# A change to a kernel

A Trainium2 kernel in raw Bass. Each change is traced through the code before it is run; then its result is given, and at the end why.

## The inputs

From the reference program:

~~~python
D_MODEL = 1024
BATCH = 1
SEQ = 512
DEPTH = 2
CHUNK = 64
N_META = 16
D_FF = 2816
N_BRANCH = 3
BRANCH_W = 512
RW_HEADS = 8
RW_HEAD = 64
RW_LORA_W = 64
RW_LORA_A = 64
RW_LORA_G = 128
RW_COLS = 3 * BRANCH_W + RW_LORA_W + RW_LORA_A + RW_LORA_G
RW_GN_EPS = 64e-5
ML_HEADS = 4
ML_HEAD = 128
ML_CONV = 4
ML_CHUNK = 64
ML_COLS = 4 * BRANCH_W + 2 * ML_HEADS
DSA_HEADS = 8
DSA_HEAD = 64
DSA_LATENT = 128
IDX_HEADS = 8
IDX_HEAD = 64
TOPK_MAX = 256
QBLOCK = 128
DSA_COLS = BRANCH_W + DSA_LATENT + IDX_HEADS * IDX_HEAD + IDX_HEAD + IDX_HEADS
GATE_COLS = N_BRANCH * D_MODEL
N_IN = RW_COLS + ML_COLS + DSA_COLS + GATE_COLS
NORM_EPS = 1e-6
kernel_name = "hybrid_rwkv7_mlstm_dsa_macaron_encoder"
_drawn_inputs = setup_inputs
def setup_inputs(seed: int = 0) -> dict:
    key = jax.random.key(seed)
    ks = iter(jax.random.split(key, 32))
    f32 = jnp.float32
    def nrm(shape, scale):
        return jax.random.normal(next(ks), shape, f32) * scale
    return {
        "x": nrm((BATCH, SEQ, D_MODEL), 1.0),
        "meta_tokens": nrm((N_META, D_MODEL), 1.0),
        "norm_gain": 1.0 + nrm((DEPTH, 6, D_MODEL), 0.02),
        "ffn_w_in": nrm((DEPTH, 2, D_MODEL, 2 * D_FF), D_MODEL ** -0.5),
        "ffn_w_out": nrm((DEPTH, 2, D_FF, D_MODEL), D_FF ** -0.5),
        "w_in": nrm((DEPTH, D_MODEL, N_IN), D_MODEL ** -0.5),
        "rw_mu": jax.random.uniform(next(ks), (DEPTH, RW_COLS), f32),
        "rw_w0": jnp.linspace(-6.5, -1.5, BRANCH_W, dtype=f32) + nrm((DEPTH, BRANCH_W), 0.1),
        "rw_w_up": nrm((DEPTH, RW_LORA_W, BRANCH_W), RW_LORA_W ** -0.5),
        "rw_a0": nrm((DEPTH, BRANCH_W), 0.1),
        "rw_a_up": nrm((DEPTH, RW_LORA_A, BRANCH_W), RW_LORA_A ** -0.5),
        "rw_g_up": nrm((DEPTH, RW_LORA_G, BRANCH_W), RW_LORA_G ** -0.5),
        "rw_k_k": 0.85 + nrm((DEPTH, BRANCH_W), 0.02),
        "rw_k_a": 1.0 + nrm((DEPTH, BRANCH_W), 0.02),
        "rw_r_k": nrm((DEPTH, RW_HEADS, RW_HEAD), 0.1),
        "rw_gn_gain": 1.0 + nrm((DEPTH, BRANCH_W), 0.02),
        "rw_gn_bias": nrm((DEPTH, BRANCH_W), 0.02),
        "ml_conv_w": nrm((DEPTH, ML_CONV, 2 * BRANCH_W), ML_CONV ** -0.5),
        "ml_conv_b": nrm((DEPTH, 2 * BRANCH_W), 0.02),
        "ml_i_bias": nrm((DEPTH, ML_HEADS), 0.1),
        "ml_f_bias": jnp.linspace(3.0, 6.0, ML_HEADS, dtype=f32) + nrm((DEPTH, ML_HEADS), 0.1),
        "ml_norm_gain": 1.0 + nrm((DEPTH, BRANCH_W), 0.02),
        "dsa_kv_norm": 1.0 + nrm((DEPTH, DSA_LATENT), 0.02),
        "dsa_w_uk": nrm((DEPTH, DSA_HEADS, DSA_HEAD, DSA_LATENT), DSA_HEAD ** -0.5),
        "dsa_w_uv": nrm((DEPTH, DSA_HEADS, DSA_LATENT, DSA_HEAD), DSA_LATENT ** -0.5),
        "w_branch": nrm((DEPTH, N_BRANCH, BRANCH_W, D_MODEL), BRANCH_W ** -0.5),
        "w_out": nrm((DEPTH, D_MODEL, D_MODEL), D_MODEL ** -0.5),
    }
def setup_inputs(seed=0):
    import zlib
    import numpy as np
    out = dict(_drawn_inputs(seed))
    spreads = {}
    factors = {'rw_k_k': 3.073,
     'rw_gn_gain': 2.938,
     'ml_conv_b': 2.812,
     'ml_i_bias': 64.0,
     'ml_norm_gain': 2.836,
     'dsa_kv_norm': 3.766}
    for name, (base, spread) in spreads.items():
        noise = np.random.default_rng([zlib.crc32(name.encode()), seed]).standard_normal(out[name].shape)
        drawn = base * np.exp(spread * noise) if base else spread * noise
        out[name] = __import__('jax').numpy.asarray(drawn.astype(out[name].dtype))
    for name, factor in factors.items():
        out[name] = (out[name] * factor).astype(out[name].dtype)
    return out
~~~

## The kernel

This version passes the check below. Parts that the changes do not touch are left out, as marked.

~~~python
import math
from contextlib import ExitStack
import numpy as np
import concourse.bass as bass
from concourse import mybir
F32 = mybir.dt.float32
F32R = mybir.dt.float32r
ALU = mybir.AluOpType
ACT = mybir.ActivationFunctionType
AX = mybir.AxisListType.X
ds = bass.ds
P = 128
D_MODEL, SEQ, N_META, DEPTH, D_FF = 1024, 512, 16, 2, 2816
T = SEQ + N_META
H2 = T // 2
KD = D_MODEL // P
KF = D_FF // P
BW = 512
RW_COLS, ML_COLS = 1792, 2056
C_IG = RW_COLS + 2048
C_DSA = RW_COLS + ML_COLS
# ... lines 22 to 24 left out
EPS = 1e-6
# ... lines 26 to 33 left out
G_NORM, G_CONVW, G_CONVB, G_MU, G_W0, G_A0, G_KK, G_KA, G_RK, G_GG, G_GB, G_MLN, G_KVN = (
    0, 48, 80, 88, 102, 106, 110, 114, 118, 122, 126, 130, 134)
G_END = 135
# ... lines 37 to 40 left out
QT = [(0, N_META)] + [(N_META + P * j, P) for j in range(SEQ // P)]
ST_ = [(s, min(P, T - s)) for s in range(0, T, P)]
class Chain:
    def __init__(self, eng, s):
        self.eng, self.s, self.n, self.base = eng, s, 0, 0
# ... lines 46 to 50 left out
        self.start, self.per = self.n, per
# ... lines 52 to 56 left out
def build_program(nc, x, meta_tokens, norm_gain, ffn_w_in, ffn_w_out, w_in, rw_mu, rw_w0, rw_w_up,
# ... lines 58 to 61 left out
    with ctx:
# ... lines 63 to 67 left out
        def S(name):
            if name not in named:
                named[name] = sem(name)
            return named[name]
        def sb(stack, name, shape, dt=F32):
            names[name] = names.get(name, 0) + 1
            return stack.enter_context(nc.sbuf_tensor(f"{name}_{names[name]}", shape, dt))
        PS = ctx.enter_context(nc.psum_tensor("PS", [P, 8, 512], F32))
        h = sb(ctx, "h", [P, KD, T])
        fo = sb(ctx, "fo", [P, KD, T])
        uh = sb(ctx, "u_high", [P, KD, T], F32R)
        ul = sb(ctx, "u_low", [P, KD, T], F32R)
        ident = sb(ctx, "ident", [P, P])
# ... lines 81 to 86 left out
        prm = sb(ctx, "prm", [P, G_END])
        rs = sb(ctx, "rs", [P, T])
        dve_own, act_own, pool_own, pe_own = sem("dve_own"), sem("act_own"), sem("pool_own"), sem("pe_own")
        landed = [sem(f"weights_landed{i}") for i in range(4)]
# ... lines 91 to 97 left out
            return (sb(st, "W", [P, 2, units, P]), sb(st, "W_high", [P, 2, units, P], F32R),
                    sb(st, "W_low", [P, 2, units, P], F32R))
        def exact(dst, wh, wl, xh, xl, first, final):
            nc.tensor.matmul(dst, wh, xh, start=first, stop=False)
            nc.tensor.matmul(dst, wh, xl, start=False, stop=False)
            return nc.tensor.matmul(dst, wl, xh, start=False, stop=final)
# ... lines 104 to 113 left out
        def clear():
            with nc.Block() as block:
                @block.sync
                def _(sp):
                    numbers = [s.num for s in sems]
                    assert numbers == list(range(numbers[0], numbers[0] + len(numbers)))
                    sp.sem_clear(range(numbers[0], numbers[-1] + 1))
# ... lines 121 to 137 left out
        def halves(ap):
            return ap.rearrange("p (a n) -> p a n", a=2)
# ... lines 140 to 143 left out
                def _(sp):
                    sp.dma_start(xt[0:N_META, 0, :], meta_tokens).then_inc(loaded, 16)
                    for j in range(4):
                        sp.dma_start(xt[:, 1 + j, :], x[0, j * P:(j + 1) * P, :]).then_inc(loaded, 16)
# ... lines 148 to 192 left out
                def _(v):
                    for f in range(KD):
                        v.wait_ge(ev["pe_to_dve"], f + 1)
                        b = 2 * (f % 4)
                        nc.vector.tensor_copy(h[:, f, 0:400], PS[:, b, 0:400])
                        nc.vector.tensor_copy(h[:, f, 400:T], PS[:, b + 1, 0:T - 400]).then_inc(ev["dve_to_pe"], 1)
# ... lines 199 to 226 left out
                def _(pe):
                    pe.wait_ge(loaded, 13 * 16)
                    nc.tensor.transpose(PS[:, 0, 0:G_MU], pa[0:G_MU, :], ident[0:G_MU, 0:G_MU])
                    n = G_END - G_MU
                    nc.tensor.transpose(PS[:, 0, G_MU:G_END], pb[0:n, :], ident[0:n, 0:n]
                                        ).then_inc(ev["pe_to_dve"], 1)
                @block.vector
                def _(v):
                    v.wait_ge(ev["pe_to_dve"], 1)
                    nc.vector.tensor_copy(prm[:], PS[:, 0, 0:G_END]).then_inc(dve_own, 1)
# ... lines 237 to 242 left out
                self.diag = sb(st, "diag", [P, len(ST_), P])
# ... lines 244 to 355 left out
                def _(act):
                    norms.scalar(act)
                @block.tensor
                def _(pe):
                    norms.tensor(pe)
                @block.vector
                def _(v):
                    norms.vector(v)
                @block.gpsimd
                def _(g):
                    norms.gpsimd(g)
# ... lines 367 to 377 left out
                        sp.sem_inc(S("split"), 2)
# ... lines 379 to 385 left out
                    def _(g):
                        norms.gpsimd(g)
                        with g.Fori(0, NI) as i:
                            for s in range(4):
                                low_part(g, 4 * i + s, W, WH, WL, s % 2, KD)
# ... lines 391 to 436 left out
        def phase_ffn_out(hh, hl, l, which):
            with ExitStack() as st:
                KH = KF // 2
# ... lines 440 to 442 left out
                with nc.Block() as block:
                    @block.sync
                    def _(sp):
                        sp.sem_inc(S("split"), 2)
# ... lines 447 to 454 left out
                    def _(g):
                        with g.Fori(0, NI) as i:
                            for s in range(4):
                                low_part(g, 4 * i + s, W, WH, WL, s % 2, KH)
                    @block.scalar
                    def _(act):
                        with act.Fori(0, NI) as i:
                            for s in range(4):
                                high_part(act, 4 * i + s, 32 * i + 16 * (s // 2) + 16, W, WH, s % 2, KH)
                    @block.tensor
                    def _(pe):
                        pe.sem_inc(tile_done, 2)
                        pe.sem_inc(dve_evac, 2)
                        with pe.Fori(0, NI) as i:
                            for s in range(4):
# ... lines 470 to 472 left out
                                for k in range(KH):
                                    for a in range(2):
                                        half = slice(a * H2, (a + 1) * H2)
# ... lines 476 to 488 left out
        def phase_proj(pj, tok, w, xh, xl, l, c0, n, small_too, post=None, pre=None):
            with ExitStack() as st:
                W, WH, WL = weight_buffers(st, KD + 1)
                wv = w[ds(l, 1)].rearrange("a (k p) n -> p (a k) n", p=P)
# ... lines 493 to 498 left out
                with nc.Block() as block:
                    @block.sync
                    def _(sp):
                        sp.sem_inc(S("split"), 2)
# ... lines 503 to 540 left out
                    def _(pe):
# ... lines 542 to 545 left out
                        def tile(t, s, weights):
                            pe.wait_ge(S("split"), t + 3)
                            pe.wait_ge(dve_evac, t + 1)
                            for k in range(KD):
                                for a in range(2):
                                    half = slice(a * H2, (a + 1) * H2)
# ... lines 552 to 589 left out
        def phase_merge(y_of, mh, ml, l, st):
            acc = sb(st, "acc", [P, 3, T])
            gt = sb(st, "gt", [P, 3, T])
            W, WH, WL = weight_buffers(st, KD)
            WB = sb(st, "W_branch", [P, 2, 3 * BW // P, P])
            wv = w_in[ds(l, 1)].rearrange("a (k p) n -> p (a k) n", p=P)
            wb = w_branch[ds(l, 1)].rearrange("a g (k p) n -> p (a g k) n", p=P)
            NI = KD // 2
            with nc.Block() as block:
                @block.sync
                def _(sp):
                    sp.sem_inc(S("split"), 2)
# ... lines 602 to 614 left out
                def _(g):
                    with g.Fori(0, NI) as i:
                        for s in range(6):
                            low_part(g, 6 * i + s, W, WH, WL, s % 2, KD)
# ... lines 619 to 632 left out
                def _(pe):
# ... lines 634 to 636 left out
                    with pe.Fori(0, NI) as i:
                        for m in range(2):
                            for s in range(3):
# ... lines 640 to 644 left out
                                for k in range(KD):
                                    for a in range(2):
                                        half = slice(a * H2, (a + 1) * H2)
# ... lines 648 to 686 left out
        def phase_end(st):
            ot = sb(st, "ot", [P, 4, D_MODEL])
# ... lines 689 to 702 left out
                def _(v):
                    for n in range(8):
                        v.wait_ge(ev["pe_to_dve"], n + 1)
                        nc.vector.tensor_copy(ot[:, n // 2, (n % 2) * 512:(n % 2) * 512 + 512], PS[:, n % 4, :]
                                              ).then_inc(ev["dve_to_pe"], 1)
                @block.sync
                def _(sp):
                    for j in range(4):
                        sp.wait_ge(ev["dve_to_pe"], 2 * j + 2)
                        sp.dma_start(out[0, j * P:(j + 1) * P, :], ot[:, j, :]).then_inc(stored, 16)
                    sp.wait_ge(stored, 64)
        def phase_rwkv(pj, tok, y_of, l, st):
# ... lines 715 to 741 left out
                def _(sp):
                    for dst, src in ((lora[0:64], rw_w_up), (lora[64:P], rw_a_up), (gup[:], rw_g_up)):
                        sp.dma_start(dst, src[ds(l, 1)].rearrange("a k n -> (a k) n")).then_inc(loaded, 16)
# ... lines 745 to 797 left out
                def _(g):
                    g.wait_ge(S("decays"), 1)
                    g.wait_ge(S("r_mixed"), 1)
                    g.tensor_tensor(r_, r_, s2[:], ALU.mult).then_inc(S("r_scaled"), 1)
# ... lines 802 to 868 left out
            flat = lambda t: t.rearrange("p a n -> p (a n)")
# ... lines 870 to 1057 left out
            with nc.Block() as block:
# ... lines 1059 to 1095 left out
                def _(act):
                    act.wait_ge(S("centred"), 1)
                    nc.scalar.activation(s3[:], y, ACT.Square).then_inc(S("y_squares"), 1)
                    act.wait_ge(S("var_recip"), 1)
                    nc.scalar.activation(rq[:], rq[:], ACT.Sqrt).then_inc(S("var_rsqrt"), 1)
                @block.tensor
                def _(pe):
# ... lines 1103 to 1113 left out
                        pe.wait_ge(S("var_wide"), m + 1)
                        token_spread(lambda j: wide[:, m, j], m).then_inc(S("var_spread"), 1)
                    pe.wait_ge(S("bonus_terms"), 1)
                    pe.wait_ge(S("scaled_out"), 1)
# ... lines 1118 to 1145 stand in the diff
                    for b in range(2):
                        sp.dma_start(wuk[64 * b:64 * b + 64],
# ... lines 1148 to 1155 stand in the diff
                                                start=True, stop=True)
# ... lines 1157 to 1296 stand in the diff
                    assert TOPK == 16 * H
                    def scores(j):
                        n, nk = QT[j][1], sum(QT[j])
                        for hd in range(H):
                            s, q = (j - 1) * H + hd, hd % 2
                            v.wait_ge(S("relu"), s + 1)
                            if hd == 0:
                                own(nc.vector.tensor_scalar(score[0:n, 0:nk], relu[0:n, q, 0:nk], wi[0:n, j, hd:hd + 1],
                                                            None, ALU.mult))
                            else:
                                own(nc.vector.scalar_tensor_tensor(
                                    out=score[0:n, 0:nk], in0=relu[0:n, q, 0:nk], scalar=wi[0:n, j, hd:hd + 1],
                                    in1=score[0:n, 0:nk], op0=ALU.mult, op1=ALU.add))
                            v.sem_inc(S("scored"), 1)
                        own(nc.vector.memset(score[0:64, nk - 64:nk], FILL))
                    def select(j):
# ... lines 1313 to 1347 stand in the diff
                            nk1 = sum(QT[j + 1])
                            b1 = bias[:, (j + 1) % 2]
# ... lines 1350 to 1358 stand in the diff
            NS = len(ST_)
            cv = sb(st, "cv", [P, 8, T])
            vt = sb(st, "vt", [P, NS, BW])
            gi, gf, bsum, msum, tmp4, one4, zer4 = (sb(st, n, [4, T]) for n in (
# ... lines 1363 to 1371 left out
            flat = lambda b: PS[:, b:b + 2].rearrange("p a n -> p (a n)")
            hy = y_of[1]
            def spans(j0):
                return ((j0, 512), (512, T)) if j0 < 512 else ((512, T),)
            with nc.Block() as block:
                @block.sync
                def _(sp):
                    for c, src in enumerate((ml_i_bias, ml_f_bias)):
                        sp.dma_start(ibf[:, c:c + 1], src[ds(l, 1)].rearrange("a h -> h a")).then_inc(loaded, 16)
# ... lines 1381 to 1440 left out
                def _(act):
# ... lines 1442 to 1447 left out
                    for j, (t0, n) in enumerate(ST_):
                        act.wait_ge(S("v_turned"), j + 1)
                        nc.scalar.activation(vt[0:n, j], PS[0:n, 4 + j % 2, :], ACT.Copy).then_inc(S("v_out"), 1)
# ... lines 1451 to 1457 left out
            with nc.Block() as block:
# ... lines 1459 to 1504 left out
                def _(v):
# ... lines 1506 to 1509 left out
                    v.wait_ge(S("spread_out"), H)
                    def decay(e):
# ... lines 1512 to 1515 left out
                        nc.vector.tensor_scalar(dd[0:n, e % 2, s0:T], nmb[0:n, hd, s0:T], at[0:n, i, hd:hd + 1], 0.0,
                                                ALU.add, ALU.min).then_inc(S("decay_log"), 1)
# ... lines 1518 to 1554 left out
                def _(act):
# ... lines 1556 to 1559 left out
                    def sums_out(hd):
                        act.wait_ge(S("summed"), NS * (hd + 1))
                        nc.scalar.activation(hy[:, hd], flat(4)[:, 0:T], ACT.Copy).then_inc(S("sums_out"), 1)
# ... lines 1563 to 1570 left out
                    act.wait_ge(S("sums_out"), H)
                    nc.scalar.activation(hq[:], hy, ACT.Square).then_inc(S("h_squares"), 1)
# ... lines 1573 to 1587 left out
        with nc.Fori(0, DEPTH) as l:
            run(phase_params, l)
            def ffn(which, post):
                with ExitStack() as st:
                    hh = sb(st, "hidden_high", [P, KF, T], F32R)
                    hl = sb(st, "hidden_low", [P, KF, T], F32R)
                    phase_ffn_in(hh, hl, l, which, post, G_NORM + KD * 4 * which)
                    phase_ffn_out(hh, hl, l, which)
            ffn(0, None)
            with ExitStack() as outer:
# ... lines 1598 to 1615 stand in the diff
                mh = sb(outer, "mixed_high", [P, KD, T], F32R)
                ml = sb(outer, "mixed_low", [P, KD, T], F32R)
                with ExitStack() as st:
                    phase_merge(y_of, mh, ml, l, st)
                clear()
                phase_proj(fo, None, w_out, mh, ml, l, 0, KD, False)
            ffn(1, (G_NORM + 3 * KD, 1.0))
# ... lines 1623 to 1640 left out
~~~

## The check

Each version is built for the chip and then run in the instruction-level simulator with its race detector on. The run must end, and the outputs must be finite and agree with the reference within bounds. A version can fail by a data race, a semaphore race, a deadlock, NaN or inf, wrong values, a read of memory that it has not written, or a refusal by the build. The simulator fills memory that was never written with NaN and refuses most reads of bytes that still belong to an earlier tile. The race detector takes semaphore waits and drains, with what follows from them, as order. Queue order serves between TensorE's matmuls and transposes, except in the row-tile case below; on another engine it does not order a compute instruction's write after an earlier compute instruction's read, whatever the distance. It also counts as data races, when nothing orders them, two engines on one PSUM bank and 32-partition quadrant, reads included; two matmuls from different row tiles of one tiling mode into one bank and quadrant; and two Pool instructions in which different Q7 cores both read or both write the same 16 partitions, the cores being counted from each operand's start partition. A wait on an engine's compute instruction covers its earlier compute instructions. Most reads of SBUF or PSUM bytes last written under another tensor's name are refused, padding included.

## Change 1, to the kernel above

~~~diff
--- before.py
+++ after.py
@@ -1118,28 +1118,91 @@
                     sums(lambda m: s2[:, m], lambda m: half_ones[:], "sum_bonus")
                     pe.wait_ge(S("sum_bonus_out"), 1)
                     sums(lambda m: pj[:, T_G], lambda m: gup[:, m * P:(m + 1) * P], "gates")
-        def phase_dsa(pj, tok, y_of, l, st):
+        class Dense:
+            UK, RING = 4, 3
+            def __init__(self, st, wv, c0, tiles, dst, bank):
+                self.W = sb(st, "dW", [P, self.RING, self.UK, P])
+                self.WH = sb(st, "dW_high", [P, self.RING, self.UK, P], F32R)
+                self.WL = sb(st, "dW_low", [P, self.RING, self.UK, P], F32R)
+                self.wv, self.c0, self.tiles, self.dst, self.bank = wv, c0, tiles, dst, bank
+                self.units = tiles * KD // self.UK
+                self.per = KD // self.UK
+                self.given, self.split, self.emptied = 0, 0, 0
+            def load(self, sp, u):
+                r, k0, c = u % self.RING, u % self.per * self.UK, self.c0 + u // self.per * P
+                if u >= self.RING:
+                    sp.wait_ge(S("d_split"), u - self.RING + 1)
+                sp.dma_start(self.W[:, r], self.wv[:, k0:k0 + self.UK, c:c + P]).then_inc(landed[r], 16)
+            def high(self, act, u):
+                r = u % self.RING
+                act.wait_ge(landed[r], 16 * (u // self.RING) + 16)
+                if u >= self.RING:
+                    act.wait_ge(S("d_unit"), u - self.RING + 1)
+                nc.scalar.activation(self.WH[:, r], self.W[:, r], ACT.Copy).then_inc(S("d_high"), 1)
+            def low(self, g, u):
+                r = u % self.RING
+                g.wait_ge(S("d_high"), u + 1)
+                g.tensor_tensor(self.WL[:, r], self.W[:, r], self.WH[:, r].bitcast(F32), ALU.subtract
+                                ).then_inc(S("d_split"), 1)
+            def blocks(self, pe, n):
+                for i in range(self.given, self.given + n):
+                    u, k, r = i // self.UK, i % KD, i // self.UK % self.RING
+                    if i % self.UK == 0:
+                        pe.wait_ge(S("d_split"), u + 1)
+                    if k == 0 and i:
+                        pe.wait_ge(S("d_out"), i // KD)
+                    for a in range(2):
+                        half = slice(a * H2, (a + 1) * H2)
+                        last = exact(PS[:, self.bank + a, 0:H2], self.WH[:, r, i % self.UK], self.WL[:, r, i % self.UK],
+                                     uh[:, k, half], ul[:, k, half], k == 0, k == KD - 1)
+                    if i % self.UK == self.UK - 1:
+                        last.then_inc(S("d_unit"), 1)
+                self.given += n
+            def after(self, act, given):
+                while KD * (self.emptied + 1) <= given:
+                    t = self.emptied
+                    act.wait_ge(S("d_unit"), self.per * (t + 1))
+                    nc.scalar.activation(halves(self.dst[:, t]), PS[:, self.bank:self.bank + 2, 0:H2], ACT.Copy
+                                         ).then_inc(S("d_out"), 1)
+                    self.emptied += 1
+                while self.split < min(self.units, given // self.UK + self.RING):
+                    self.high(act, self.split)
+                    self.split += 1
+        def phase_dsa(pj, tok, pj_ml, y_of, l, st):
             H = 8
             Q0, CKV, QI, KI = 0, 4, 5, 9
             qlat = sb(st, "qlat", [P, H, T])
             wuk = sb(st, "wuk", [P, 4, P])
             wuv = sb(st, "wuv", [P, H, 64])
-            sq = sb(st, "dsa_sq", [P, T])
             ckv_tok = sb(st, "ckv_tok", [P, 5, P])
             wi = sb(st, "wi", [P, 5, H])
             relu = sb(st, "relu", [P, 2, T])
             score = sb(st, "score", [P, T])
             best = sb(st, "best", [P, 8])
             bias = sb(st, "bias", [P, 2, T])
-            lg = sb(st, "lg", [P, 2, T])
+            lg = sb(st, "lg", [P, 3, T])
             pt = sb(st, "pt", [P, 2, 5, P])
             ot = sb(st, "ot_dsa", [P, H, P])
-            stat = sb(st, "stat", [P, 2, 4])
+            diag = sb(st, "diag_dsa", [P, 2, P])
+            stat = sb(st, "stat", [P, 3, 4])
+            sq = lg[:, 2]
             flat = lambda b: PS[:, b:b + 2].rearrange("p a n -> p (a n)")
             ckv = pj[:, CKV]
             NQ = len(QT)
+            dense = Dense(st, w_in[ds(l, 1)].rearrange("a (k p) n -> p (a k) n", p=P), RW_COLS, 16, pj_ml, 6)
+            START = (8, 4, 4)
+            TWO, THREE = ((2, 2), (2, 2)), ((1, 2), (1, 2), (1, 1))
+            PER_STEP = (TWO + THREE + TWO + TWO + THREE + TWO + TWO) * 2 + ((0, 0),) * H
+            share = lambda e: PER_STEP[e]
+            given_after = [sum(START) + sum(sum(share(i)) for i in range(e + 1)) for e in range(NQ * H)]
+            assert given_after[-1] == 16 * KD
             def spans(nk):
                 return ((0, min(nk, 512)),) + (((512, nk),) if nk > 512 else ())
+            def meta(j):
+                return PS[0:N_META, 6, 0:P] if j == NQ - 1 else PS[0:N_META, 4, 3 * P:4 * P]
+            def ahead(j, hd):
+                return ("logits", j, hd) if hd < H else ("index", j + 1, hd - H) if j + 2 < NQ else (
+                    "logits", j + 1, hd - H) if j + 1 < NQ else None
             with nc.Block() as block:
                 @block.sync
                 def _(sp):
@@ -1148,8 +1211,71 @@
                                      dsa_w_uk[ds(l, 1)].rearrange("o (a b) d c -> b d (o a) c", b=2)[b]
                                      ).then_inc(loaded, 16)
                     sp.dma_start(wuv[:], dsa_w_uv[ds(l, 1)].rearrange("o h c d -> c (o h) d")).then_inc(loaded, 16)
+                    for u in range(dense.units):
+                        dense.load(sp, u)
+                @block.gpsimd
+                def _(g):
+                    for u in range(dense.units):
+                        dense.low(g, u)
                 @block.tensor
                 def _(pe):
+                    def index(j, hd):
+                        t0, n = QT[j + 1]
+                        s, b, q = j * H + hd, 64 * (hd % 2), hd % 2
+                        if hd >= 2:
+                            pe.wait_ge(S("relu"), s - 1)
+                        elif j:
+                            pe.wait_ge(S("logits_out"), (j - 1) * H + 7 + hd)
+                        for k0, k1 in spans(t0 + n):
+                            last = nc.tensor.matmul(flat(2 * q)[0:n, k0:k1], pj[b:b + 64, QI + hd // 2, t0:t0 + n],
+                                                    pj[b:b + 64, KI, k0:k1], start=True, stop=True)
+                        last.then_inc(S("index"), 1)
+                    def logits(j, hd):
+                        t0, n = QT[j]
+                        e, q = j * H + hd, hd % 2
+                        if hd < 2 and j + 1 < NQ:
+                            pe.wait_ge(S("relu"), j * H + 7 + hd)
+                        elif e >= 2:
+                            pe.wait_ge(S("logits_out"), e - 1)
+                        for k0, k1 in spans(t0 + n):
+                            last = nc.tensor.matmul(flat(2 * q)[0:n, k0:k1], qlat[:, hd, t0:t0 + n],
+                                                    pj[:, CKV, k0:k1], start=True, stop=True)
+                        last.then_inc(S("logits"), 1)
+                    def turn(j, hd):
+                        n = QT[j][1]
+                        e = j * H + hd
+                        pe.wait_ge(S("diagonal"), e + 1)
+                        if e >= 1:
+                            pe.wait_ge(S("probs_turned_out"), e)
+                        if hd == 0 and j:
+                            pe.wait_ge(S("y"), j)
+                        if hd == 0 and j == NQ - 1:
+                            pe.wait_ge(S("d_out"), dense.tiles)
+                        for m in range(j + 1):
+                            k0, kn = QT[m]
+                            dst = meta(j)[:, 0:n] if m == 0 else PS[0:kn, 4, (m - 1) * P:(m - 1) * P + n]
+                            last = nc.tensor.matmul(dst, lg[0:n, e % 3, k0:k0 + kn], diag[0:n, e % 2, 0:n],
+                                                    start=True, stop=True)
+                        last.then_inc(S("probs_turned"), 1)
+                    def values(j, hd):
+                        n = QT[j][1]
+                        e = j * H + hd
+                        pe.wait_ge(S("probs_turned_out"), e + 1)
+                        if e >= 1:
+                            pe.wait_ge(S("value"), e)
+                        for m in range(j + 1):
+                            k0, kn = QT[m]
+                            last = nc.tensor.matmul(PS[:, 5, 0:n], ckv_tok[0:kn, m], pt[0:kn, e % 2, m, 0:n],
+                                                    start=m == 0, stop=m == j)
+                        last.then_inc(S("value_made"), 1)
+                    def outputs(j):
+                        n = QT[j][1]
+                        pe.wait_ge(S("value"), (j + 1) * H)
+                        for hd in range(H):
+                            b = 64 * (hd % 2)
+                            last = nc.tensor.matmul(PS[b:b + 64, 4, (hd // 2) * P:(hd // 2) * P + n], wuv[:, hd],
+                                                    ot[:, hd, 0:n], start=True, stop=True)
+                        last.then_inc(S("y_made"), 1)
                     pe.wait_ge(S("ckv_squares"), 1)
                     for a in range(2):
                         last = nc.tensor.matmul(PS[:, a, 0:H2], ones[:], sq[:, a * H2:(a + 1) * H2],
@@ -1157,140 +1283,130 @@
                     last.then_inc(S("ckv_sum"), 1)
                     pe.wait_ge(loaded, 48)
                     for hd in range(H):
-                        b, m = 64 * (hd % 2), hd % 3 + 1
-                        if hd >= 3:
-                            pe.wait_ge(S("qlat"), hd - 2)
+                        b, m = 64 * (hd % 2), hd % 2 + 1
+                        if hd >= 2:
+                            pe.wait_ge(S("qlat"), hd - 1)
                         for a in range(2):
                             last = nc.tensor.matmul(PS[:, 2 * m + a, 0:H2], wuk[b:b + 64, hd // 2],
                                                     pj[b:b + 64, Q0 + hd // 2, a * H2:(a + 1) * H2],
                                                     start=True, stop=True)
                         last.then_inc(S("qlat_made"), 1)
+                    dense.blocks(pe, START[0])
                     pe.wait_ge(S("ckv"), 1)
                     for j, (t0, n) in enumerate(QT):
                         last = nc.tensor.transpose(PS[0:n, j // 4, (j % 4) * P:(j % 4 + 1) * P],
                                                    pj[:, CKV, t0:t0 + n], ident[:])
                     last.then_inc(S("ckv_turned"), 1)
+                    pe.wait_ge(S("qlat"), H)
+                    pe.wait_ge(S("ckv_turned_out"), 1)
+                    index(0, 0)
+                    index(0, 1)
+                    dense.blocks(pe, START[1])
+                    for j, (t0, n) in enumerate(QT):
+                        if j + 1 < NQ:
+                            index(j, 2)
+                            index(j, 3)
+                            if j:
+                                values(j - 1, H - 1)
+                            else:
+                                dense.blocks(pe, START[2])
+                            index(j, 4)
+                            index(j, 5)
+                            if j:
+                                outputs(j - 1)
+                            index(j, 6)
+                            index(j, 7)
+                            logits(j, 0)
+                            logits(j, 1)
+                        else:
+                            values(j - 1, H - 1)
+                            outputs(j - 1)
+                        for hd in range(H):
+                            before, between = share(j * H + hd)
+                            what = ahead(j, hd + 2)
+                            if what:
+                                (logits if what[0] == "logits" else index)(*what[1:])
+                            dense.blocks(pe, before)
+                            turn(j, hd)
+                            dense.blocks(pe, between)
+                            if hd:
+                                values(j, hd - 1)
+                    values(NQ - 1, H - 1)
+                    outputs(NQ - 1)
                 @block.scalar
                 def _(act):
-                    nc.scalar.activation(sq[:], ckv, ACT.Square).then_inc(S("ckv_squares"), 1)
+                    def relus(j, hd):
+                        s, q = j * H + hd, hd % 2
+                        n1, nk1 = QT[j + 1][1], sum(QT[j + 1])
+                        act.wait_ge(S("index"), s + 1)
+                        if s >= 2:
+                            act.wait_ge(S("scored"), s - 1)
+                        nc.scalar.activation(relu[0:n1, q, 0:nk1], flat(2 * q)[0:n1, 0:nk1], ACT.Relu
+                                             ).then_inc(S("relu"), 1)
+                    def exponentials(j, hd):
+                        n, nk = QT[j][1], sum(QT[j])
+                        q = (j * H + hd) % 3
+                        act.wait_ge(S("max"), j * H + hd + 1)
+                        nc.scalar.activation(lg[0:n, q, 0:nk], lg[0:n, q, 0:nk], ACT.Exp,
+                                             bias=stat[0:n, q, 1:2], accum_out=stat[0:n, q, 2:3]
+                                             ).then_inc(S("exp"), 1)
+                    def turned_out(j, hd):
+                        n = QT[j][1]
+                        e = j * H + hd
+                        q = e % 2
+                        act.wait_ge(S("probs_turned"), e + 1)
+                        if e >= 2:
+                            act.wait_ge(S("value_made"), e - 1)
+                        if j:
+                            nc.scalar.activation(pt[:, q, 1:j + 1, 0:n], PS[:, 4, 0:j * P].rearrange(
+                                "p (m n) -> p m n", n=P)[:, :, 0:n], ACT.Copy)
+                        nc.scalar.activation(pt[0:N_META, q, 0, 0:n], meta(j)[:, 0:n], ACT.Copy
+                                             ).then_inc(S("probs_turned_out"), 1)
+                    def value_out(j, hd):
+                        n = QT[j][1]
+                        e = j * H + hd
+                        act.wait_ge(S("value_made"), e + 1)
+                        if j and hd == 0:
+                            act.wait_ge(S("y_made"), j)
+                        nc.scalar.activation(ot[:, hd, 0:n], PS[:, 5, 0:n], ACT.Copy).then_inc(S("value"), 1)
+                    nc.scalar.activation(sq, ckv, ACT.Square).then_inc(S("ckv_squares"), 1)
                     act.wait_ge(S("ckv_recip"), 1)
                     nc.scalar.activation(rs[:], rs[:], ACT.Sqrt).then_inc(S("ckv_rsqrt"), 1)
                     for hd in range(H):
                         act.wait_ge(S("qlat_made"), hd + 1)
-                        m = hd % 3 + 1
+                        m = hd % 2 + 1
                         nc.scalar.activation(halves(qlat[:, hd]), PS[:, 2 * m:2 * m + 2, 0:H2], ACT.Copy,
                                              scale=0.125).then_inc(S("qlat"), 1)
-                @block.vector
-                def _(v):
-                    own = Chain(v, dve_own)
-                    v.wait_ge(S("ckv_sum"), 1)
-                    own(nc.vector.tensor_scalar(halves(rs[:]), PS[:, 0:2, 0:H2], 1.0 / P, EPS, ALU.mult, ALU.add))
-                    nc.vector.reciprocal(rs[:], rs[:]).then_inc(S("ckv_recip"), 1)
-                    v.wait_ge(S("ckv_rsqrt"), 1)
-                    nc.vector.scalar_tensor_tensor(out=ckv, in0=ckv, scalar=prm[:, G_KVN:G_KVN + 1], in1=rs[:],
-                                                   op0=ALU.mult, op1=ALU.mult).then_inc(S("ckv"), 1)
+                        if hd == 3:
+                            dense.after(act, 0)
+                    dense.after(act, START[0])
                     for j, (t0, n) in enumerate(QT):
-                        nc.vector.tensor_scalar(wi[0:n, j], tok[0:n, j, 0:H], 512.0 ** -0.5, None, ALU.mult)
-                    v.wait_ge(S("ckv_turned"), 1)
-                    for j, (t0, n) in enumerate(QT):
-                        nc.vector.tensor_copy(ckv_tok[0:n, j], PS[0:n, j // 4, (j % 4) * P:(j % 4 + 1) * P])
-            clear()
-            with nc.Block() as block:
-                @block.tensor
-                def _(pe):
-                    def index(j):
-                        t0, n = QT[j]
+                        if j + 1 < NQ:
+                            if j == 0:
+                                relus(0, 0)
+                                relus(0, 1)
+                                dense.after(act, START[0] + START[1])
+                            relus(j, 2)
+                            relus(j, 3)
+                            if j:
+                                value_out(j - 1, H - 1)
+                            else:
+                                dense.after(act, sum(START))
+                            for hd in range(4, H):
+                                relus(j, hd)
+                        else:
+                            value_out(j - 1, H - 1)
+                        exponentials(j, 0)
                         for hd in range(H):
-                            s, b, q = (j - 1) * H + hd, 64 * (hd % 2), hd % 2
-                            if s >= 2:
-                                pe.wait_ge(S("relu"), s - 1)
-                            if hd < 2 and j > 1:
-                                pe.wait_ge(S("logits_out"), (j - 1) * H)
-                            for k0, k1 in spans(t0 + n):
-                                last = nc.tensor.matmul(flat(2 * q)[0:n, k0:k1], pj[b:b + 64, QI + hd // 2, t0:t0 + n],
-                                                        pj[b:b + 64, KI, k0:k1], start=True, stop=True)
-                            last.then_inc(S("index"), 1)
-                    for j, (t0, n) in enumerate(QT):
-                        nk = t0 + n
-                        if j + 1 < NQ:
-                            index(j + 1)
-                        def logits(hd):
-                            e, q = j * H + hd, hd % 2
-                            if j + 1 < NQ and hd < 2:
-                                pe.wait_ge(S("relu"), (j + 1) * H)
-                            if e >= 2:
-                                pe.wait_ge(S("logits_out"), e - 1)
-                            for k0, k1 in spans(nk):
-                                last = nc.tensor.matmul(flat(2 * q)[0:n, k0:k1], qlat[:, hd, t0:t0 + n],
-                                                        pj[:, CKV, k0:k1], start=True, stop=True)
-                            last.then_inc(S("logits"), 1)
-                        def values(hd):
-                            e, q = j * H + hd, hd % 2
-                            pe.wait_ge(S("probs"), e + 1)
-                            if e >= 1:
-                                pe.wait_ge(S("probs_turned_out"), e)
-                            for m in range(j + 1):
-                                k0, kn = QT[m]
-                                dst = PS[0:kn, 5, 0:n] if m == 0 else PS[0:kn, 4, (m - 1) * P:(m - 1) * P + n]
-                                last = nc.tensor.transpose(dst, lg[0:n, q, k0:k0 + kn], ident[0:n, 0:n])
-                            last.then_inc(S("probs_turned"), 1)
-                            pe.wait_ge(S("probs_turned_out"), e + 1)
-                            if e >= 1:
-                                pe.wait_ge(S("value"), e)
-                            for m in range(j + 1):
-                                k0, kn = QT[m]
-                                last = nc.tensor.matmul(PS[:, 6, 0:n], ckv_tok[0:kn, m], pt[0:kn, q, m, 0:n],
-                                                        start=m == 0, stop=m == j)
-                            last.then_inc(S("value_made"), 1)
-                        logits(0)
-                        logits(1)
-                        for hd in range(H):
-                            if hd + 2 < H:
-                                logits(hd + 2)
-                            values(hd)
-                        pe.wait_ge(S("value"), (j + 1) * H)
-                        if j:
-                            pe.wait_ge(S("y"), j)
-                        for hd in range(H):
-                            b = 64 * (hd % 2)
-                            last = nc.tensor.matmul(PS[b:b + 64, 7, (hd // 2) * P:(hd // 2) * P + n], wuv[:, hd],
-                                                    ot[:, hd, 0:n], start=True, stop=True)
-                        last.then_inc(S("y_made"), 1)
-                @block.scalar
-                def _(act):
-                    for j, (t0, n) in enumerate(QT):
-                        nk = t0 + n
-                        for hd in range(H if j + 1 < NQ else 0):
-                            s, q = j * H + hd, hd % 2
-                            n1, nk1 = QT[j + 1][1], QT[j + 1][0] + QT[j + 1][1]
-                            act.wait_ge(S("index"), s + 1)
-                            if s >= 2:
-                                act.wait_ge(S("scored"), s - 1)
-                            nc.scalar.activation(relu[0:n1, q, 0:nk1], flat(2 * q)[0:n1, 0:nk1], ACT.Relu
-                                                 ).then_inc(S("relu"), 1)
-                        def exponentials(hd):
-                            q = hd % 2
-                            act.wait_ge(S("max"), j * H + hd + 1)
-                            nc.scalar.activation(lg[0:n, q, 0:nk], lg[0:n, q, 0:nk], ACT.Exp,
-                                                 bias=stat[0:n, q, 1:2], accum_out=stat[0:n, q, 2:3]
-                                                 ).then_inc(S("exp"), 1)
-                        exponentials(0)
-                        for hd in range(H):
-                            e, q = j * H + hd, hd % 2
                             if hd + 1 < H:
-                                exponentials(hd + 1)
-                            act.wait_ge(S("probs_turned"), e + 1)
-                            if e >= 2:
-                                act.wait_ge(S("value_made"), e - 1)
-                            if j:
-                                nc.scalar.activation(pt[:, q, 1:j + 1, 0:n], PS[:, 4, 0:j * P].rearrange(
-                                    "p (m n) -> p m n", n=P)[:, :, 0:n], ACT.Copy)
-                            nc.scalar.activation(pt[0:N_META, q, 0, 0:n], PS[0:N_META, 5, 0:n], ACT.Copy
-                                                 ).then_inc(S("probs_turned_out"), 1)
-                            act.wait_ge(S("value_made"), e + 1)
-                            if j and hd == 0:
-                                act.wait_ge(S("y_made"), j)
-                            nc.scalar.activation(ot[:, hd, 0:n], PS[:, 6, 0:n], ACT.Copy).then_inc(S("value"), 1)
+                                exponentials(j, hd + 1)
+                            turned_out(j, hd)
+                            dense.after(act, given_after[j * H + hd])
+                            if hd:
+                                value_out(j, hd - 1)
+                            if hd >= 6 and j + 2 < NQ:
+                                relus(j + 1, hd - 6)
+                    value_out(NQ - 1, H - 1)
                 @block.vector
                 def _(v):
                     own = Chain(v, dve_own)
@@ -1313,35 +1429,58 @@
                         n, nk = QT[j][1], sum(QT[j])
                         own(nc.vector.max(best[0:n], score[0:n, 0:nk]))
                         own(nc.vector.match_replace(score[0:n, 0:nk], best[0:n], score[0:n, 0:nk], TAKEN))
+                    def outputs_out(j):
+                        t0, n = QT[j]
+                        v.wait_ge(S("y_made"), j + 1)
+                        nc.vector.tensor_copy(y_of[2][:, :, t0:t0 + n], PS[:, 4].rearrange(
+                            "p (a n) -> p a n", n=P)[:, :, 0:n]).then_inc(S("y"), 1)
+                    v.wait_ge(S("ckv_sum"), 1)
+                    own(nc.vector.tensor_scalar(halves(rs[:]), PS[:, 0:2, 0:H2], 1.0 / P, EPS, ALU.mult, ALU.add))
+                    nc.vector.reciprocal(rs[:], rs[:]).then_inc(S("ckv_recip"), 1)
+                    v.wait_ge(S("ckv_rsqrt"), 1)
+                    nc.vector.scalar_tensor_tensor(out=ckv, in0=ckv, scalar=prm[:, G_KVN:G_KVN + 1], in1=rs[:],
+                                                   op0=ALU.mult, op1=ALU.mult).then_inc(S("ckv"), 1)
+                    for j, (t0, n) in enumerate(QT):
+                        own(nc.vector.tensor_scalar(wi[0:n, j], tok[0:n, j, 0:H], 512.0 ** -0.5, None, ALU.mult))
                     own(nc.vector.memset(bias[:, 0, 0:N_META], 0.0))
+                    v.wait_ge(S("ckv_turned"), 1)
+                    for j, (t0, n) in enumerate(QT):
+                        own(nc.vector.tensor_copy(ckv_tok[0:n, j], PS[0:n, j // 4, (j % 4) * P:(j % 4 + 1) * P]))
+                    v.sem_inc(S("ckv_turned_out"), 1)
                     for j, (t0, n) in enumerate(QT):
                         nk = t0 + n
                         more = j + 1 < NQ
                         if more:
                             scores(j + 1)
+                        if j:
+                            outputs_out(j - 1)
                         def maxima(hd):
-                            e, q = j * H + hd, hd % 2
+                            e = j * H + hd
+                            q = e % 3
                             v.wait_ge(S("logits"), e + 1)
-                            if e >= 2:
-                                v.wait_ge(S("probs_turned"), e - 1)
+                            if e >= 3:
+                                v.wait_ge(S("probs_turned"), e - 2)
                             own(nc.vector.tensor_tensor_reduce(
-                                out=lg[0:n, q, 0:nk], in0=flat(2 * q)[0:n, 0:nk], in1=bias[0:n, j % 2, 0:nk],
+                                out=lg[0:n, q, 0:nk], in0=flat(2 * (hd % 2))[0:n, 0:nk], in1=bias[0:n, j % 2, 0:nk],
                                 scale=1.0, scalar=TAKEN, op0=ALU.add, op1=ALU.max, accum_out=stat[0:n, q, 0:1]))
                             v.sem_inc(S("logits_out"), 1)
                             own(nc.vector.tensor_scalar(stat[0:n, q, 1:2], stat[0:n, q, 0:1], -1.0, None, ALU.mult))
                             v.sem_inc(S("max"), 1)
                         maxima(0)
+                        maxima(1)
                         for hd in range(H):
-                            e, q = j * H + hd, hd % 2
-                            if hd + 1 < H:
-                                maxima(hd + 1)
+                            e = j * H + hd
+                            q = e % 3
                             if more:
                                 select(j + 1)
                             v.wait_ge(S("exp"), e + 1)
                             own(nc.vector.reciprocal(stat[0:n, q, 3:4], stat[0:n, q, 2:3]))
-                            own(nc.vector.tensor_scalar(lg[0:n, q, 0:nk], lg[0:n, q, 0:nk], stat[0:n, q, 3:4], None,
-                                                        ALU.mult))
-                            v.sem_inc(S("probs"), 1)
+                            if e >= 2:
+                                v.wait_ge(S("probs_turned"), e - 1)
+                            nc.vector.tensor_scalar(diag[0:n, e % 2, 0:n], ident[0:n, 0:n], stat[0:n, q, 3:4], None,
+                                                    ALU.mult).then_inc(S("diagonal"), 1)
+                            if hd + 2 < H:
+                                maxima(hd + 2)
                             if more:
                                 select(j + 1)
                         if more:
@@ -1350,9 +1489,7 @@
                             own(nc.vector.tensor_scalar(b1[:, 0:nk1], score[:, 0:nk1], TAKEN, NEG,
                                                         ALU.not_equal, ALU.mult))
                             own(nc.vector.memset(b1[0:64, nk1 - 64:nk1], NEG))
-                        v.wait_ge(S("y_made"), j + 1)
-                        nc.vector.tensor_copy(y_of[2][:, :, t0:t0 + n], PS[:, 7].rearrange(
-                            "p (a n) -> p a n", n=P)[:, :, 0:n]).then_inc(S("y"), 1)
+                    outputs_out(NQ - 1)
         def phase_mlstm(pj, tok, y_of, l, st):
             H = 4
             MQ, MK, MV, MO = 0, 4, 8, 12
@@ -1598,18 +1735,22 @@
                 y_dsa = sb(outer, "y_dsa", [P, 4, T])
                 y_of = (fo[:, 0:4], fo[:, 4:8], y_dsa[:])
                 with ExitStack() as st:
-                    pj = sb(st, "pj", [P, 16, T])
+                    pj = sb(st, "pj_rw", [P, 14, T])
+                    phase_proj(pj, None, w_in, uh, ul, l, 0, 14, False, (G_NORM + KD, 0.5), G_NORM + 2 * KD)
+                    phase_rwkv(pj, None, y_of, l, st)
+                    clear()
+                with ExitStack() as st:
                     tok = sb(st, "tok", [P, 5, 16])
-                    for name, branch, c0, n, small_too in (
-                            ("rw", phase_rwkv, 0, 14, False), ("dsa", phase_dsa, C_DSA, 9, True),
-                            ("ml", phase_mlstm, RW_COLS, 16, False)):
-                        if name == "rw":
-                            phase_proj(pj, tok, w_in, uh, ul, l, c0, n, small_too, (G_NORM + KD, 0.5), G_NORM + 2 * KD)
-                        else:
-                            phase_proj(pj, tok, w_in, uh, ul, l, c0, n, small_too)
-                        with ExitStack() as st2:
-                            branch(pj, tok, y_of, l, st2)
+                    pj_ml = sb(st, "pj_ml", [P, 16, T])
+                    with ExitStack() as st2:
+                        pj = sb(st2, "pj_dsa", [P, 10, T])
+                        phase_proj(pj, tok, w_in, uh, ul, l, C_DSA, 9, True)
+                        with ExitStack() as st3:
+                            phase_dsa(pj, tok, pj_ml, y_of, l, st3)
                         clear()
+                    with ExitStack() as st2:
+                        phase_mlstm(pj_ml, tok, y_of, l, st2)
+                    clear()
                 if debug is not None:
                     debug(nc, "fo", fo, l)
                     debug(nc, "y_dsa", y_dsa, l)
~~~

### Trace

1. The hunks, in the diff's order:
   - New class `Dense`: buffers `dW`, `dW_high`, `dW_low` ([P,3,4,P]), semaphores `landed[0..2]`, `d_high`, `d_split`, `d_unit`, `d_out`, PSUM banks 6 and 7.
   - `phase_dsa` setup: `pj_ml` argument, `lg` and `stat` with three slots, `diag_dsa`, `sq` moved into `lg[:, 2]`, `PER_STEP`, `meta`, `ahead`.
   - Sync and Pool: 32 loads and 32 low parts.
   - Tensor: index and logits on banks 0-3, turning on bank 4 (meta columns there or in bank 6), values on 5, outputs on 4. The clear between the two old blocks goes.
   - Scalar: new order, `dense.after` interleaved.
   - Vector: `ckv_turned_out`, `diagonal`, late `outputs_out`.
   - Outer code: `pj_rw` (14 tiles), `pj_ml` (16), `pj_dsa` (10), and no separate ml projection.

2. Space in the DSA phase.
   - h, fo, uh, ul take 4×16896 = 67584. y_dsa 8448, tok 320, pj_ml 33792, pj_dsa 21120.
   - DSA tensors: qlat 16896, wuk 2048, wuv 2048, ckv_tok 2560, wi 160, relu 4224, score 2112, best 32, bias 4224, lg 6336, pt 5120, ot 4096, diag 1024, stat 48, Dense 3×6144 = 18432, in all 69360.
   - The sum is 200624, and prm, ident, rs and ones add 3676, giving 204300.
   - The Trainium skill's SBUF page leaves about 208 KiB, so about 8,500 bytes remain for the constants on left-out lines. Their size is not printed, so a small doubt stays.

3. Does dense work total 16 tiles? The seven groups hold 2+3+2+2+3+2+2 = 16 steps of 8 blocks per group, so 56 blocks. Twice that is 112, plus START 16 = 128 = 16×8. The tuple has 32+8 = 40 steps, matching NQ·H. The columns end at 1792+2048, the old ml range, and uh/ul were still read by the ml projection after DSA before.

4. Dense ring.
   - `load(3)` waits `d_split` ≥ 1. `low(0)` waits `d_high`, so both readers of slot 0 are done. Each `landed[r]` has one DMA in flight: `high(3)` waits for 32.
   - `high(3)` waits `d_unit` ≥ 1, so WH[0] is free. `low(3)` waits `d_high` ≥ 4 and inherits that for WL[0]. Load 31 waits `d_split` ≥ 29. The ring is ordered.

5. Can PE wait for a tile drain that ACT issues later?
   - `blocks` waits `d_out` ≥ t at i = 8t. Given counts run 8, 12, 16, 20, 24, 27, 30, 32, so a tile boundary always falls at the end of a step.
   - Step e=0: i=16 waits `d_split` ≥ 5 and `d_out` ≥ 2. `after(8)` issued high 3 and 4, and `after(16)` emptied tile 1. After the turn, i=18,19 finish unit 4. ACT then takes `turned_out` and `after(20)`, whose `high(7)` needs `d_unit` ≥ 5, already reachable.
   - Step e=3: i=28 starts unit 7, and `after(24)` issued through high 8.
   - Step e=31: 128 given, tile 15 is emptied right after `turned_out(3,7)`. `turn(4,0)` waits `d_out` ≥ 16 before bank 6 takes the meta columns. No cycle.

6. Preamble banks. Sum uses 0,1; qlat uses 2-5; dense uses 6,7. PE's `ckv` wait follows DVE's read of 0,1. The first index waits `qlat` ≥ 8 and `ckv_turned_out` ≥ 1, raised after owned copies. The left-out Chain body is read as increment then wait, as the neighbouring `sem_inc` uses require.

7. Score banks.
   - `index(j,hd)` for hd ≥ 2 waits `relu` ≥ s-1, the count after s-2 is read.
   - `index(1,0)` is issued at step (0,6) and waits `logits_out` ≥ 7, so maxima of hd 6 has read banks 0,1. `index(1,1)` waits for 8.
   - `logits(1,0)` waits `relu` ≥ 15, and `logits(1,1)` waits 16. `logits(4,0)`, e=32, waits `logits_out` ≥ 31. Parity keeps row tiles 0 and 64 of index in separate banks.

8. Is `lg` overwritten early? `maxima(e)` uses e%3 and waits `probs_turned` ≥ e-2, so turn e-3 is complete. At e=3 this is 1. `diag` e%2 waits `probs_turned` ≥ e-1, so turn e-2 is complete. `sq` in slot 2 was read before `ckv_sum`, which DVE awaited. `stat` slots follow the same ring; the unowned diagonal write reads slot e%3 while `maxima(e+2)` writes (e+2)%3, and its owned wait then covers the diagonal write.

9. Turning as a matmul: out = lg.T @ diag, with diag = ident × reciprocal, all n×n elements written, so the scale lands on each query column. Both operands are fp32, and masked exponentials are finite. Meta occupies columns 384-511 of bank 4 for j ≤ 3, where m reaches 3 and ends at 383. For j=4, m=4 fills 384-511 and meta is bank 6. Every write has start=True and no open group shares the bank.

10. Bank 4 between users. `outputs(j-1)` comes after `values(j-1,7)`, which waited `probs_turned_out` ≥ 8j. `outputs_out` reads after `y_made` ≥ j, and `turn(j,0)` waits `y` ≥ j. ACT reads bank 4 only after that turn. Bank 5: `values(e)` waits `value` ≥ e. `ot` is rewritten only after `y_made` ≥ j, and `pt` after `value_made` ≥ e-1.

11. Deadlock across j. At j=1, DVE `scores(2)` wants relus 8..15. ACT issued 8 and 9 at steps (0,6) and (0,7), then 10, 11, `value_out(0,7)`, and 12..15. PE's order is index 2,3, `values(0,7)`, index 4,5, `outputs(0)`, index 6,7, logits 0,1. `values(0,7)` needs `value` ≥ 7, given by `value_out(0,6)`. DVE then passes `outputs_out(0)` and maxima. At j=4 `ahead` gives None after hd 5, and the PE, ACT and DVE tails match.

12. Names and sizes. `pj_ml` is written whole by 16 drains under its own name before mlstm reads it. `pj_dsa` needs tiles 0..9, KI = 9 being the last. `pj_rw` holds the 14 projected tiles; whether rwkv uses tiles 14 and 15 as scratch is on lines left out, as is any use of `tok` there. Semaphore names grow by about five.

13. Legality: Pool touches only SBUF, both dense accumulations start their own bank, and ACT and DVE never share a PSUM bank without a wait chain. The riskiest new access is meta into bank 6, closed by `pe.wait_ge(S("d_out"), dense.tiles)`. No printed fault is found. The residual risks are the left-out constants in the space sum and the left-out rwkv lines. The forecast is a pass.

Verdict before the run: it passes the check (chance of passing: 83 in 100).

### Result

The version passed the check. It also gave the right result on a Trainium2 chip.

## Why change 1 passed

A near version failed with a data race:

~~~text
PsumBankConflict: PSUM bank conflict (core 0): Activation READ(PS) and the earlier PE WRITE(PS) both use PSUM bank 5, partitions 0-31, and nothing orders them: the earlier instruction is PE instruction #6995 and engine Activation is only synchronized with PE instructions through #6982.
Prior Instruction I-6390 :  PE Matmult wait:S[probs_turned_out]>=1 out=[dt.float32@PS_set+2688:[[4096, 128], [1, 16]]] in=[dt.float32@pt_1_set:[[1280, 16], [1, 16]], dt.float32@ckv_tok_1_set:[[640, 16], [1, 128]]] start_tensor_calc=True stop_tensor_calc=True tile_size=(32, 128) tile_position=(0, 0)  update:S[value_made]++1
[cut]
~~~

From that version to this one:

~~~diff
--- before.py
+++ after.py
@@ -1192,11 +1192,13 @@
             dense = Dense(st, w_in[ds(l, 1)].rearrange("a (k p) n -> p (a k) n", p=P), RW_COLS, 16, pj_ml, 6)
             START = (8, 4, 4)
-            PER_STEP = ((1, 2), (1, 2), (1, 1), (1, 2), (1, 2), (1, 1), (2, 2), (2, 2))
-            LAST_STEPS = ((1, 1),) * H
-            share = lambda e: LAST_STEPS[e % H] if e // H == NQ - 1 else PER_STEP[e % H]
+            TWO, THREE = ((2, 2), (2, 2)), ((1, 2), (1, 2), (1, 1))
+            PER_STEP = (TWO + THREE + TWO + TWO + THREE + TWO + TWO) * 2 + ((0, 0),) * H
+            share = lambda e: PER_STEP[e]
             given_after = [sum(START) + sum(sum(share(i)) for i in range(e + 1)) for e in range(NQ * H)]
             assert given_after[-1] == 16 * KD
             def spans(nk):
                 return ((0, min(nk, 512)),) + (((512, nk),) if nk > 512 else ())
+            def meta(j):
+                return PS[0:N_META, 6, 0:P] if j == NQ - 1 else PS[0:N_META, 4, 3 * P:4 * P]
             def ahead(j, hd):
                 return ("logits", j, hd) if hd < H else ("index", j + 1, hd - H) if j + 2 < NQ else (
@@ -1248,7 +1250,9 @@
                         if hd == 0 and j:
                             pe.wait_ge(S("y"), j)
+                        if hd == 0 and j == NQ - 1:
+                            pe.wait_ge(S("d_out"), dense.tiles)
                         for m in range(j + 1):
                             k0, kn = QT[m]
-                            dst = PS[0:kn, 5, 0:n] if m == 0 else PS[0:kn, 4, (m - 1) * P:(m - 1) * P + n]
+                            dst = meta(j)[:, 0:n] if m == 0 else PS[0:kn, 4, (m - 1) * P:(m - 1) * P + n]
                             last = nc.tensor.matmul(dst, lg[0:n, e % 3, k0:k0 + kn], diag[0:n, e % 2, 0:n],
                                                     start=True, stop=True)
@@ -1258,10 +1262,9 @@
                         e = j * H + hd
                         pe.wait_ge(S("probs_turned_out"), e + 1)
-                        if e >= 2:
-                            pe.wait_ge(S("value"), e - 1)
-                        c = P + P * (e % 2)
+                        if e >= 1:
+                            pe.wait_ge(S("value"), e)
                         for m in range(j + 1):
                             k0, kn = QT[m]
-                            last = nc.tensor.matmul(PS[:, 5, c:c + n], ckv_tok[0:kn, m], pt[0:kn, e % 2, m, 0:n],
+                            last = nc.tensor.matmul(PS[:, 5, 0:n], ckv_tok[0:kn, m], pt[0:kn, e % 2, m, 0:n],
                                                     start=m == 0, stop=m == j)
                         last.then_inc(S("value_made"), 1)
@@ -1358,5 +1361,5 @@
                             nc.scalar.activation(pt[:, q, 1:j + 1, 0:n], PS[:, 4, 0:j * P].rearrange(
                                 "p (m n) -> p m n", n=P)[:, :, 0:n], ACT.Copy)
-                        nc.scalar.activation(pt[0:N_META, q, 0, 0:n], PS[0:N_META, 5, 0:n], ACT.Copy
+                        nc.scalar.activation(pt[0:N_META, q, 0, 0:n], meta(j)[:, 0:n], ACT.Copy
                                              ).then_inc(S("probs_turned_out"), 1)
                     def value_out(j, hd):
@@ -1366,6 +1369,5 @@
                         if j and hd == 0:
                             act.wait_ge(S("y_made"), j)
-                        c = P + P * (e % 2)
-                        nc.scalar.activation(ot[:, hd, 0:n], PS[:, 5, c:c + n], ACT.Copy).then_inc(S("value"), 1)
+                        nc.scalar.activation(ot[:, hd, 0:n], PS[:, 5, 0:n], ACT.Copy).then_inc(S("value"), 1)
                     nc.scalar.activation(sq, ckv, ACT.Square).then_inc(S("ckv_squares"), 1)
                     act.wait_ge(S("ckv_recip"), 1)
~~~

Bank 5 could most easily have broken. PE runs `turn(j, hd)` before `values(j, hd - 1)`, while ACT runs `turned_out(j, hd)`, which waits for that turn and, from e = 2, for the values of e-2, but not for `values(j, hd - 1)`.

In the near version, meta probabilities and values shared bank 5. The message's PE write has offset 2688 = 5·512 + 128 and `wait:S[probs_turned_out]>=1`, so it is the values matmul of e = 0. The ACT read is likely `turned_out` of e = 1 on `PS[0:N_META, 5, 0:n]`. It is ordered only through the turn, likely #6982, and not through #6995. Disjoint columns do not help: the check and the Trainium skill's PSUM page both count the bank and quadrant.

Here `meta(j)` puts that read in bank 4, or in bank 6 for the last j. In the head loop bank 5 then holds values alone, with `pe.wait_ge(S("value"), e)` before each write from e = 1 on and `value_made` before each read. The weaker `value` ≥ e-1, with two column ranges, would have let a write meet the previous value's read.

Bank 4 is kept by `probs_turned_out` ≥ e before each turn and by `y` ≥ j at a new j. For the last j, bank 6 is kept by `pe.wait_ge(S("d_out"), dense.tiles)` at its first head and by `probs_turned_out` ≥ e between its heads. The near version was not run on a chip.

The trace in hindsight. The forecast was right. Steps 9 and 10 decided it: meta leaves bank 5, columns 384-511 of bank 4 are free up to j = 3, and `values` waits for `value` ≥ e. Step 10 omitted the `probs_turned_out` ≥ e wait that guards bank 4 between heads. Step 13 called bank 6 the riskiest access, while the near version broke on bank 5. The doubts in step 2 (constants against about 8,500 spare bytes) and step 12 (scratch use of `pj_rw` and `tok`) rested on left-out lines, and the pass settles them. Step 6 took the body of `Chain` as increment then wait, also from left-out lines.

To carry over. When PE work for one head is reordered around another head's drain, list every ACT and DVE reader of each PSUM bank and check that each PE write and each of these readers are ordered one way or the other, since separate columns of one bank and quadrant give no protection.
